# A change to a kernel

A Trainium2 kernel in raw Bass. Each change is traced through the code before it is run; then its result is given, and at the end why.

## The inputs

From the reference program:

~~~python
D_MODEL = 1024
BATCH = 1
SEQ = 512
DEPTH = 4
N_MIXERS = 3
N_HEADS = 16
HEAD_DIM = 64
Q_DIM = N_HEADS * HEAD_DIM
N_KV_HEADS = 4
GQA_GROUP = N_HEADS // N_KV_HEADS
WINDOW = 128
BLOCK = 128
GMLP_WIDTH = D_MODEL
GMLP_CHUNK = 128
GMLP_GROUPS = 8
GMLP_GROUP_DIM = GMLP_WIDTH // GMLP_GROUPS
KV_RANK = 128
IDX_HEADS = 8
IDX_DIM = 64
TOPK_MAX = 256
REL_BUCKETS = 32
REL_MAX_DIST = 128
D_FF = 2816
CONV_WIDTH = 3
EPS = 1e-6
SWA_IN = (N_HEADS + 2 * N_KV_HEADS) * HEAD_DIM
DSA_SPLITS = (Q_DIM, Q_DIM + KV_RANK, Q_DIM + KV_RANK + IDX_HEADS * IDX_DIM, Q_DIM + KV_RANK + IDX_HEADS * IDX_DIM + IDX_DIM)
DSA_IN = DSA_SPLITS[3] + IDX_HEADS
kernel_name = 'hybrid_swa_gmlp_dsa_convffn'
~~~

The reference program's inputs, by name, type and shape:

~~~text
x: float32 [1, 512, 1024]
rel_bias: float32 [32, 16]
l0_norm_pre_mix: float32 [1024]
l0_norm_post_mix: float32 [1024]
l0_attn_w_in: float32 [1024, 1536]
l0_attn_sinks: float32 [16]
l0_attn_w_out: float32 [1024, 1024]
l0_norm_pre_ffn: float32 [1024]
l0_norm_post_ffn: float32 [1024]
l0_ffn_w_up: float32 [1024, 5632]
l0_ffn_conv_w: float32 [3, 5632]
l0_ffn_conv_b: float32 [5632]
l0_ffn_w_down: float32 [2816, 1024]
l1_norm_pre_mix: float32 [1024]
l1_norm_post_mix: float32 [1024]
l1_gmlp_w_in: float32 [1024, 2048]
l1_gmlp_ln_g: float32 [1024]
l1_gmlp_ln_b: float32 [1024]
l1_gmlp_w_s: float32 [8, 128, 128]
l1_gmlp_b_s: float32 [8, 128]
l1_gmlp_w_out: float32 [1024, 1024]
l1_norm_pre_ffn: float32 [1024]
l1_norm_post_ffn: float32 [1024]
l1_ffn_w_up: float32 [1024, 5632]
l1_ffn_conv_w: float32 [3, 5632]
l1_ffn_conv_b: float32 [5632]
l1_ffn_w_down: float32 [2816, 1024]
l2_norm_pre_mix: float32 [1024]
l2_norm_post_mix: float32 [1024]
l2_dsa_w_in: float32 [1024, 1736]
l2_dsa_kv_norm: float32 [128]
l2_dsa_kidx_norm: float32 [64]
l2_dsa_w_uk: float32 [128, 16, 64]
l2_dsa_w_uv: float32 [128, 16, 64]
l2_dsa_w_out: float32 [1024, 1024]
l2_norm_pre_ffn: float32 [1024]
l2_norm_post_ffn: float32 [1024]
l2_ffn_w_up: float32 [1024, 5632]
l2_ffn_conv_w: float32 [3, 5632]
l2_ffn_conv_b: float32 [5632]
l2_ffn_w_down: float32 [2816, 1024]
l3_norm_pre_mix: float32 [1024]
l3_norm_post_mix: float32 [1024]
l3_attn_w_in: float32 [1024, 1536]
l3_attn_sinks: float32 [16]
l3_attn_w_out: float32 [1024, 1024]
l3_norm_pre_ffn: float32 [1024]
l3_norm_post_ffn: float32 [1024]
l3_ffn_w_up: float32 [1024, 5632]
l3_ffn_conv_w: float32 [3, 5632]
l3_ffn_conv_b: float32 [5632]
l3_ffn_w_down: float32 [2816, 1024]
~~~

## The kernel

This version passes the check below. Parts that the changes do not touch are left out, as marked.

~~~python
import math
from contextlib import ExitStack
import numpy as np
import concourse.bass as bass
from concourse import mybir
P = 128
D = 1024
SEQ = 512
DEPTH = 4
KT = D // P
TT = SEQ // P
HEADS = 16
HD = 64
KV_HEADS = 4
PAIRS = HEADS // 2
FF = 2816
FFT = FF // P
# ... lines 18 to 23 left out
EPS = 1e-6
RING = 4
RAW = 4
AHEAD = RING
KINDS = [i % 3 for i in range(DEPTH)]
# ... lines 29 to 34 stand in the diff
BASE = [sum(LAYER_SLABS[:i]) for i in range(DEPTH)]
DOWN = [b + n - DOWN_SLOTS for b, n in zip(BASE, LAYER_SLABS)]
SLABS = sum(LAYER_SLABS)
UNITS = PAIRS * TT
DOUBLES = UNITS // 2
# ... lines 40 to 56 left out
        tables.append(rows)
    return np.concatenate(tables, axis=1)
def build(nc, slabs, x_in, gains, conv, sinks, rel_bias, onehot, wsT, ln_g, ln_b, b_s, kv_g, kidx_g, out):
    f32, f32r, bf16 = mybir.dt.float32, mybir.dt.float32r, mybir.dt.bfloat16
    ALU = mybir.AluOpType
# ... lines 62 to 67 stand in the diff
            return ctx.enter_context(nc.sbuf_tensor(name, shape, dt))
        def sem(name):
            return ctx.enter_context(nc.semaphore(name))
# ... lines 71 to 77 stand in the diff
        act = sb("act", [P, 24, SEQ])
        act_r = nc.alloc_sbuf_tensor_at("act_r", [P, 24, SEQ], f32r, offset=act_at)
        a_hi = sb("a_hi", [P, 2, SEQ], f32r)
        a_lo = sb("a_lo", [P, 2, SEQ], f32r)
        vbuf = sb("vbuf", [P, TT, D])
        work_at = nc.sbuf_base
        work = sb("work", [P, 4, D])
        work_r = nc.alloc_sbuf_tensor_at("work_r", [P, 4, D], f32r, offset=work_at)
        bias_at = nc.sbuf_base
        bias = sb("bias", [P, HEADS, 2 * P])
        bias_r = nc.alloc_sbuf_tensor_at("bias_r", [P, HEADS, 2 * P], f32r, offset=bias_at)
        g_post_at = nc.sbuf_base
        g_post = sb("g_post", [P, D])
        g_post_r = nc.alloc_sbuf_tensor_at("g_post_r", [P, D], f32r, offset=g_post_at)
        g_pre_at = nc.sbuf_base
# ... lines 93 to 98 stand in the diff
        sink_sb = sb("sink_sb", [P, 2, HEADS])
        nsink = sb("nsink", [P, 2, HEADS])
        kv_gain = sb("kv_gain", [P, P])
        kidx_gain = sb("kidx_gain", [P, HD])
        rb_sb = sb("rb_sb", [BUCKETS, HEADS])
        ss = sb("ss", [P, 16])
        ms = sb("ms", [P, 16])
# ... lines 106 to 116 left out
        ps = ctx.enter_context(nc.psum_tensor("ps", [P, 8, SEQ], f32))
        raw_in = [sem(f"raw_in{r}") for r in range(RAW)]
        hi_made = sem("hi_made")
        lo_made = sem("lo_made")
# ... lines 121 to 123 left out
        w_used = sem("w_used")
        x_loaded = [sem(f"x_loaded{t}") for t in range(TT)]
        consts_in = sem("consts_in")
# ... lines 127 to 147 left out
        xn_made = sem("xn_made")
        xn_T = sem("xn_T")
        h_hi_made = sem("h_hi_made")
        h_made = sem("h_made")
        tap2 = sem("tap2")
        tap1 = sem("tap1")
        tap0 = sem("tap0")
        silu_done = sem("silu_done")
        gated = sem("gated")
        a_hi_made = sem("a_hi_made")
        a_made = sem("a_made")
        s_made = sem("s_made")
# ... lines 160 to 165 stand in the diff
        op_lo = sem("op_lo")
        t1_hi = sem("t1_hi")
        t1_lo = sem("t1_lo")
        s1_hi = sem("s1_hi")
# ... lines 170 to 245 left out
        EXTRA = 3
        AFTER_POOL = {}
        for L in ATT:
            if KINDS[L] == 2:
                AFTER_POOL[BASE[L]] = BASE[L] + 20
        EARLY = 4
        SQUARES = TT + 2 * TT * (2 * DEPTH - 1) + TT - 1
        EARLY_TILES = {}
        for L, (b, kind) in enumerate(zip(BASE, KINDS)):
# ... lines 255 to 259 left out
        flat_bias = bias.rearrange("p h s -> p (h s)")
# ... lines 261 to 270 left out
        def made(c):
            return c + 1 - EARLY * passed(c) - STEPS * sum(n + FFT + STEPS <= c for n in DOWN)
        def raw_slot(c):
            return (made(c) - 1) % RAW
        def raw_count(c):
            return 16 * ((made(c) - 1) // RAW + 1)
        def dram(c):
            L = max(i for i in range(DEPTH) if BASE[i] <= c)
            c -= (DOWN_SLOTS - FFT) * L
            n = DOWN[L] - (DOWN_SLOTS - FFT) * L
            return n + 2 * (c - n - FFT - STEPS) + 1 if c >= n + FFT else c
# ... lines 282 to 301 left out
        HALF = SEQ // 2
        def quarters(j):
            return [flat_act[:, 2 * SEQ * j + HALF * q:2 * SEQ * j + HALF * (q + 1)] for q in range(4)]
        def s1_place(j):
            return flat_bias[:, 3 * SEQ + HALF * j:3 * SEQ + HALF * (j + 1)] if j < STEPS - 1 else flat_act[:, 0:HALF]
        def pa_place(j):
            return flat_vbuf[:, SEQ * j:SEQ * (j + 1)] if j < 8 else flat_bias[:, SEQ * (j - 8):SEQ * (j - 7)]
# ... lines 309 to 325 left out
        def s1_parts(j):
            if j < S1_AHEAD:
                start = 3 * SEQ + HALF * j
                return work_r[:, 2 + j // 4, HALF * (j % 4):HALF * (j % 4 + 1)], \
                    bias_r.rearrange("p h s -> p (h s)")[:, start:start + HALF]
            q = j - S1_AHEAD
            return h_hi[:, q, 0:HALF], h_lo[:, q, 0:HALF]
        def pa_parts(j):
            r = j % PA_RING
# ... lines 335 to 340 stand in the diff
            return act[:, 17 + 2 * i, :]
        def u3_place(i):
            return act[:, 13 + 2 * i, :]
        def t1_slot(L, j):
            return DOWN[L] + FFT + j
        def second_slot(L, j):
            return DOWN[L] + FFT + STEPS + j
# ... lines 348 to 407 left out
        def _(sp):
# ... lines 409 to 419 left out
            def ring(c, i=0):
                sp.wait_ge(lo_made, 4 * i + (made(c) - RAW))
                sp.dma_start(raw[:, raw_slot(c), :], slabs[4 * i + dram(c)]).then_inc(raw_in[raw_slot(c)], 16)
            def ring_slabs(first, end):
                loops = (end - first) // RAW
                with sp.Fori(0, loops) as i:
                    for r in range(RAW):
                        ring(first + r, i)
                for c in range(first + RAW * loops, end):
                    ring(c)
            def early_slabs(n):
                sets = passed(n) - 1
                if sets:
                    sp.wait_ge(early_lo, EARLY * sets)
                if n in BASE:
                    sp.wait_ge(t1_lo, STEPS * BASE.index(n))
                for j in range(EARLY):
                    sp.dma_start(early_raw(n + j), slabs[dram(n + j)]).then_inc(early_in[j], 16)
            for L, kind in enumerate(KINDS):
                n1 = BASE[L] + IN_SLABS[kind] + OUT_SLABS
# ... lines 440 to 444 left out
                else:
                    if L == 0:
                        ring_slabs(EARLY, EARLY + RAW)
                        sp.wait_ge(rows_out, 32)
                        sp.dma_start(bias[:, :, :], bias_dram[0]).then_inc(bias_in, 16)
                        ring_slabs(EARLY + RAW, EARLY + 2 * RAW)
                        sp.dma_start(conv_sb[:, :, :, :], conv).then_inc(consts_in, 16)
                        sp.dma_start(kv_gain[:, :], kv_g.partition_broadcast(P)).then_inc(consts_in, 16)
                        sp.dma_start(kidx_gain[:, :], kidx_g.partition_broadcast(P)).then_inc(consts_in, 16)
                    ring_slabs(BASE[L] + EARLY + (2 * RAW if L == 0 else 0), n1)
                    if kind == 0:
                        sp.wait_ge(sw_added, 2 * DOUBLES * (ATT[L] // 2 + 1))
# ... lines 457 to 463 stand in the diff
                    ring(second_slot(L, j))
            sp.wait_ge(x_new, TT * 2 * DEPTH + 1)
            sp.dma_start(out[0, toks(TT - 1), SEQ:D], x[:, TT - 1, SEQ:D]).then_inc(out_done, 16)
            sp.wait_ge(out_done, 16 * (TT + 1))
        @block.gpsimd
        def _(pool):
# ... lines 470 to 484 left out
            def swa_probs(L):
# ... lines 486 to 491 left out
                def part(d):
# ... lines 493 to 521 left out
            def at_probs(n):
                for d in range(DOUBLES):
                    pool.wait_ge(at_recip, d + 1)
                    for i, b in enumerate(at_tiles(d)):
                        j, probs = 2 * (d % 2) + i, at_scored(d, i)
                        pool.tensor_tensor(probs, probs, rden[:, j, :].unsqueeze(2).to_broadcast([P, 2, (b + 1) * P]),
                                           ALU.mult).then_inc(at_norm, 1)
                    if d in (5, 7):
                        split_lo(n + 16 + d // 2, n + 17 + d // 2)
            def split_lo(n, end):
                pool.wait_ge(lo_made, made(n) - 1)
                for c in range(n, end):
# ... lines 534 to 552 stand in the diff
                    pool.wait_ge(op_lo, STEPS * L + j + 1)
                    pool.dma_start(t1_place(j), even[:, 0:SEQ]).then_inc(t1_first, 16)
                    pool.wait_ge(t1_first, t1_count(L, j))
                    pool.dma_start(t1_place(j), even[:, SEQ:D], accum_op=ALU.add).then_inc(t1_in, 16)
            for L, kind in enumerate(KINDS):
                if kind == 1:
# ... lines 559 to 563 left out
                if kind == 2:
# ... lines 565 to 568 left out
                                           pattern=[[-1, P]], channel_multiplier=1).then_inc(isc_causal, 1)
                    split_lo(BASE[L] + 8, BASE[L] + 14)
                    mask_bias(ATT[L])
                    split_lo(BASE[L] + 14, BASE[L] + 18)
                if kind == 0:
# ... lines 574 to 580 stand in the diff
            squares = [0]
            def split_hi(c, i=0):
                if isinstance(i, int):
                    c, i = c + 4 * i, 0
                    if c >= SLABS:
                        return
                sc.wait_ge(raw_in[raw_slot(c)], 64 // RAW * i + raw_count(c))
                if made(c) > RING:
                    sc.wait_ge(w_used, 4 * i + (c - (RING + EARLY if early(c - RING) else RING) + 1))
                if isinstance(i, int) and summed(c):
                    L = max(k for k in range(DEPTH) if DOWN[k] <= c)
                    j, odd = divmod(c - DOWN[L], 2)
                    sc.wait_ge(t_made, t_count(L, j, 3 + odd))
                sc.activation(w_hi[:, c % RING, :], raw[:, raw_slot(c), :], ACT.Copy).then_inc(hi_made, 1)
            def split_early(c):
                n = max(b for b in EARLY_TILES if b <= c)
                sc.wait_ge(early_in[c - n], 16 * passed(n))
                sc.activation(weight(0, c), early_raw(c), ACT.Copy).then_inc(early_hi, 1)
# ... lines 599 to 616 left out
            def norm_steps(k, n):
                post = k > 0
                def root(places, source, column, done):
# ... lines 620 to 624 left out
                    sc.activation(rt[:, column:column + 1], ss[:, column:column + 1], ACT.Sqrt,
                                  bias=eps[:, 0:1], scale=1.0 / D).then_inc(done, 1)
# ... lines 627 to 843 left out
            def dsa_in(L):
# ... lines 845 to 880 left out
                def evac_q(m, used):
                    sc.wait_ge(w_used, used)
                    sc.activation(act[:, Q_AT + m, :], ps[:, 4 + m % 4, :], ACT.Copy, scale=HD ** -0.5).then_inc(q_ev, 1)
                    split_hi(used - 1 + AHEAD)
                evac_q(0, n + 7)
                for o in range(16):
# ... lines 887 to 891 left out
                    sc.activation(dst, ps[:, o % 4, :], ACT.Copy).then_inc(kvp_ev, 1)
# ... lines 893 to 896 left out
            def ffn_up(L, n0):
                def tap(c, i, e):
                    n = 4 * i + (n0 + 2 * c)
                    sc.wait_ge(w_used, n + e + 1)
                    if not e and not (isinstance(i, int) and i == 0):
                        sc.wait_ge(gated, 2 * i + (FFT * L + c - 1))
                    sc.wait_ge(consts_in, 16 * EXTRA)
# ... lines 904 to 909 stand in the diff
                def pair(c, i=0):
                    tap(c, i, 0)
                    tap(c, i, 1)
# ... lines 913 to 925 stand in the diff
                operand(L, 1)
                pair(1, end - 1)
                s1(L, 4)
                s1(L, 5)
                operand(L, 2)
                s1(L, 6)
# ... lines 932 to 943 left out
            def operand(L, j):
# ... lines 945 to 953 left out
            def s1(L, j):
# ... lines 955 to 959 left out
            def ffn_down(L, k):
# ... lines 961 to 963 left out
                def t1(j):
                    slot = t1_slot(L, j)
# ... lines 966 to 973 left out
                def pa(j):
# ... lines 975 to 977 left out
                    hi, _ = pa_parts(j)
# ... lines 979 to 1060 left out
            for L, kind in enumerate(KINDS):
# ... lines 1062 to 1078 left out
                n1 = n0 + IN_SLABS[kind]
# ... lines 1080 to 1090 left out
        def _(ve):
            def split_lo(c, i=0):
                if isinstance(i, int):
                    c, i = c + 4 * i, 0
                    if c >= SLABS:
                        return
                if c in AFTER_POOL.values() and isinstance(i, int) and i == 0:
                    ve.wait_ge(lo_made, made(c) - 1)
                ve.wait_ge(hi_made, 4 * i + made(c))
                ve.tensor_tensor(w_lo[:, c % RING, :], raw[:, raw_slot(c), :], w_hi[:, c % RING, :].bitcast(f32),
                                 ALU.subtract).then_inc(lo_made, 1)
            def split_early(c):
                ve.wait_ge(early_hi, early_made(c))
                ve.tensor_tensor(weight(1, c), early_raw(c), weight(0, c).bitcast(f32),
                                 ALU.subtract).then_inc(early_lo, 1)
            def norm_steps(k):
                p0, q0 = TT * (k - 1), TT * k
                if k == 0:
                    ve.wait_ge(gains_in, 16)
                else:
                    ve.wait_ge(gains_in, 32 * k + (16 if k < 2 * DEPTH else 0))
                def y(t):
                    ve.wait_ge(post_rt, p0 + t + 1)
# ... lines 1114 to 1119 stand in the diff
                def add(t):
                    ve.wait_ge(post_y, p0 + t + 1)
                    ve.tensor_tensor(x[:, t, :], x[:, t, :], work[:, 0, :], ALU.add).then_inc(x_new, 1)
                def norm(t):
# ... lines 1124 to 1128 left out
                    ve.scalar_tensor_tensor(work[:, 2 + t % 2, :], x[:, t, :], rinv[:, 4 + t:5 + t], g_pre[:, :],
                                            ALU.mult, ALU.mult).then_inc(xn_made, 1)
                def lo(t):
                    ve.wait_ge(h_hi_made, q0 + t + 1)
                    ve.tensor_tensor(h_lo[:, :, toks(t)], ps[:, 2 * t:2 * t + 2, :].rearrange(
                        "p a (k t) -> p (a k) t", t=P), h_hi[:, :, toks(t)].bitcast(f32), ALU.subtract).then_inc(h_made, 1)
                def last_tile():
                    t = TT - 1
                    ve.wait_ge(squared, SQUARES + 1)
                    ve.tensor_scalar(ms[:, t:t + 1], ss[:, t:t + 1], 1.0 / D, EPS, ALU.mult, ALU.add).then_inc(tail_ms, 1)
                    ve.wait_ge(x_new, p0 + t)
                    for half in range(2):
                        ve.wait_ge(squared, SQUARES + 1 + half)
                        cols = slice(half * SEQ, (half + 1) * SEQ)
                        ve.tensor_tensor(work[:, 0, cols], ps[:, 2 * t + half, :], g_post[:, cols], ALU.mult).then_inc(tail_z, 1)
# ... lines 1144 to 1152 left out
            def norms(k, n):
                y, add, norm, lo, last_tile = norm_steps(k)
# ... lines 1155 to 1162 left out
            def down(n0, tiles, a0, first=False):
                def a_part(c, i=0):
                    hi, lo = input_places(c, tiles)
# ... lines 1166 to 1188 left out
            def attention(L):
                n, a = BASE[L], ATT[L]
                nw = n + IN_SLABS[2]
                def scored(d, i):
# ... lines 1193 to 1198 left out
                    if tail:
                        for e in range(2):
                            ve.tensor_tensor_reduce(
                                places[:, e, 0:tail], ps[:, 2 * i + e, 0:tail], mask[:, b - 1, 0:tail],
                                scale=-1.0, scalar=3.0e38, op0=ALU.add, op1=ALU.min,
                                accum_out=mx[:, j, e:e + 1]).then_inc(at_tail, 1)
                    for e in range(2):
# ... lines 1206 to 1208 left out
                        last = ve.tensor_tensor_reduce(
                            places[:, e, tail:w], ps[:, 2 * i + e, tail:w], bias[:, h, near - (w - tail):near],
                            scale=-1.0, scalar=mx[:, j, e:e + 1] if tail else 3.0e38, op0=ALU.add, op1=ALU.min,
# ... lines 1212 to 1390 left out
            def dsa_in(L):
# ... lines 1392 to 1445 left out
                for b in reversed(range(1, TT)):
                    ve.wait_ge(top_rep, (rounds - 1) * (TT - 1) + b)
                    ve.tensor_scalar(mask[:, b - 1, 0:(b + 1) * P], act[:, SC_AT + b - 1, 0:(b + 1) * P],
                                     0.5 * (FUTURE + TAKEN), MASKED, ALU.is_gt, ALU.mult).then_inc(mask_made, 1)
            def ffn_up(L, n0):
                def taps(c, i):
                    par = c % 2
                    u0 = 4 * i + (UP_SLABS * L + 2 * c)
                    for tap, done, before, sh in ((1, tap1, tap2, 1), (0, tap0, tap1, 2)):
                        for e in range(2):
                            y = work[:, par, e * SEQ + sh:(e + 1) * SEQ]
                            t = 4 * i + (2 * c + e)
# ... lines 1458 to 1463 stand in the diff
                    ve.tensor_tensor(act[:, 2 * i + c, :], work[:, c % 2, 0:SEQ], work[:, c % 2, SEQ:D],
                                     ALU.mult).then_inc(gated, 1)
                def pair(c, i=0):
                    taps(c, i)
# ... lines 1468 to 1479 stand in the diff
                s1(L, 1)
                first_sum(L, 0)
                s1(L, 2)
                s1(L, 3)
                operand(L, 1)
# ... lines 1485 to 1509 left out
            def s1(L, j):
                hi, lo = s1_parts(j)
                ve.wait_ge(s1_hi, STEPS * L + j + 1)
                ve.tensor_tensor(lo, s1_place(j), hi.bitcast(f32), ALU.subtract).then_inc(s1_lo, 1)
            def operand(L, j):
                hi, lo = op_parts(j)
                ve.wait_ge(op_hi, STEPS * L + j + 1)
                ve.tensor_tensor(lo, act[:, 2 * j:2 * j + 2, :], hi.bitcast(f32), ALU.subtract).then_inc(op_lo, 1)
            def first_sum(L, j):
                even = DOWN[L] + 2 * j
                b11, b12 = raw[:, raw_slot(even), 0:SEQ], raw[:, raw_slot(even), SEQ:D]
# ... lines 1521 to 1524 left out
            def odd_sum(L, j):
                even, odd = DOWN[L] + 2 * j, DOWN[L] + 2 * j + 1
                b12, b22 = raw[:, raw_slot(even), SEQ:D], raw[:, raw_slot(odd), SEQ:D]
                ve.wait_ge(raw_in[raw_slot(odd)], raw_count(odd))
                ve.tensor_tensor(b22, b22, b12, ALU.subtract).then_inc(t_made, 1)
            def next_sum(L, j):
                even, odd = DOWN[L] + 2 * j, DOWN[L] + 2 * j + 1
                b11, b12 = raw[:, raw_slot(even), 0:SEQ], raw[:, raw_slot(even), SEQ:D]
# ... lines 1533 to 1535 left out
            def last_sum(L, j):
                even, odd = DOWN[L] + 2 * j, DOWN[L] + 2 * j + 1
                b21, t2 = raw[:, raw_slot(odd), 0:SEQ], raw[:, raw_slot(even), SEQ:D]
                ve.wait_ge(t_made, t_count(L, j, 3))
                ve.tensor_tensor(b21, b21, t2, ALU.add).then_inc(t_made, 1)
            def ffn_down(L, k):
                n0, n = DOWN[L], DOWN[L] + DOWN_SLOTS
                def t1(j):
                    slot = t1_slot(L, j)
# ... lines 1545 to 1551 left out
                def pa(j):
                    hi, lo = pa_parts(j)
# ... lines 1554 to 1566 left out
                def c12(i):
                    ve.wait_ge(m_done, (TT - 1) * (k - 1) + i + 1)
                    ve.tensor_tensor(ps[:, 5 + 2 * i, :], ps[:, 2 * i + 1, :], p1_place(i), ALU.subtract).then_inc(c12_made, 1)
                def c22(i):
                    ve.wait_ge(c21_made, 2 * L + i + 1)
                    ve.wait_ge(c12_made, 2 * L + i + 1)
                    ve.tensor_tensor(ps[:, 2 * i + 1, :], ps[:, 2 * i + 1, :], d_place(i), ALU.subtract).then_inc(c22_made, 1)
# ... lines 1574 to 1683 left out
        def _(pe):
            def forward(c, i, bank, part=range(KT), cols=slice(0, SEQ)):
                s = c % RING
                if part[0] == 0:
                    pe.wait_ge(lo_made, 4 * i + made(c))
                for k in part:
                    hi, lo = w_hi[:, s, k * P:(k + 1) * P], w_lo[:, s, k * P:(k + 1) * P]
                    pe.matmul(ps[:, bank, cols], hi, h_hi[:, k, cols], start=k == 0, stop=False)
                    pe.matmul(ps[:, bank, cols], hi, h_lo[:, k, cols], start=False, stop=False)
                    last = pe.matmul(ps[:, bank, cols], lo, h_hi[:, k, cols], start=False, stop=k == KT - 1)
                if part[-1] == KT - 1:
                    last.then_inc(w_used, 1)
# ... lines 1696 to 2078 left out
            def dsa_in(L):
# ... lines 2080 to 2127 left out
                for m in range(1, PAIRS - 1):
# ... lines 2129 to 2131 left out
                        pe.wait_ge(q_ev, PAIRS * a + m - 3)
                    forward(n + 8 + m, 0, 4 + m % 4)
            def ffn_up(L, n0):
                def pair(c, i=0):
                    par = c % 2
# ... lines 2137 to 2145 stand in the diff
                def product(bank, parts, at, slot, cols, begin, end, onto=False):
                    hi, lo = parts
                    s = slot % RING
                    pe.matmul(ps[:, bank, :], hi[at], w_hi[:, s, cols], start=begin, stop=False, skip_group_check=onto)
                    pe.matmul(ps[:, bank, :], hi[at], w_lo[:, s, cols], start=False, stop=False, skip_group_check=onto)
                    return pe.matmul(ps[:, bank, :], lo[at], w_hi[:, s, cols], start=False, stop=end, skip_group_check=onto)
# ... lines 2152 to 2157 left out
                def p7(j, i):
                    return product(5 + 2 * i, op_parts(j), (slice(None), 0, tile(i)), n0 + 2 * j + 1, high, j == 0, j == STEPS - 1)
                def p4(j, i):
                    return product(2 * i, op_parts(j), (slice(None), 1, tile(i)), n0 + 2 * j + 1, low, j == 0, j == STEPS - 1)
# ... lines 2162 to 2165 left out
                def p3(j, i):
                    return product(5 + 2 * i, pa_parts(j), (slice(None), 1, tile(i)), second_slot(L, j), high, False, j == STEPS - 1, True)
# ... lines 2168 to 2203 left out
                for i in range(2):
                    p1(j, i).then_inc(p1_done, 1)
                    done = p6(j, i)
# ... lines 2207 to 2295 left out
    def forward(w):
        n = w.shape[1] // P
        return list(w.reshape(KT, P, n, P).transpose(2, 1, 0, 3).reshape(n, P, D))
# ... lines 2299 to 2301 left out
    slabs = []
    for L, kind in enumerate(KINDS):
# ... lines 2304 to 2324 left out
    for L in range(DEPTH):
        gains += [get[f"l{L}_{n}"] for n in ("norm_pre_mix", "norm_post_mix", "norm_pre_ffn", "norm_post_ffn")]
    conv = []
    for L in range(DEPTH):
# ... lines 2329 to 2347 left out
~~~

## The check

Each version is built for the chip and then run in the instruction-level simulator with its race detector on. The run must end, and the outputs must be finite and agree with the reference within bounds. A version can fail by a data race, a semaphore race, a deadlock, NaN or inf, wrong values, a read of memory that it has not written, or a refusal by the build. The simulator fills memory that was never written with NaN and refuses most reads of bytes that still belong to an earlier tile. The race detector takes semaphore waits and drains, with what follows from them, as order. Queue order serves between TensorE's matmuls and transposes, except in the row-tile case below; on another engine it does not order a compute instruction's write after an earlier compute instruction's read, whatever the distance. It also counts as data races, when nothing orders them, two engines on one PSUM bank and 32-partition quadrant, reads included; two matmuls from different row tiles of one tiling mode into one bank and quadrant; and two Pool instructions in which different Q7 cores both read or both write the same 16 partitions, the cores being counted from each operand's start partition. A wait on an engine's compute instruction covers its earlier compute instructions. Most reads of SBUF or PSUM bytes last written under another tensor's name are refused, padding included.

## Change 1, to the kernel above

~~~diff
--- before.py
+++ after.py
@@ -29,6 +29,7 @@
 IN_SLABS = {0: 12, 1: 16, 2: 16}
 OUT_SLABS = D // P
 UP_SLABS = 2 * FFT
+FAST, FAST_END = 4, 18
 STEPS = FFT // 2
 DOWN_SLOTS = FFT + 2 * STEPS
 LAYER_SLABS = [IN_SLABS[k] + OUT_SLABS + UP_SLABS + DOWN_SLOTS for k in KINDS]
@@ -62,6 +63,7 @@
     ACT = mybir.ActivationFunctionType
     AX = mybir.AxisListType
     bias_dram = [nc.dram_tensor(f"bias_dram{t}", [P, HEADS, 2 * P], f32, kind="Internal").ap() for t in range(2)]
+    x_dram = nc.dram_tensor("x_dram", [TT, P, D], f32, kind="Internal").ap()
     bias_rows = nc.dram_tensor("bias_rows", [HEADS, 2 * REV], f32, kind="Internal").ap()
     with ExitStack() as ctx:
         def sb(name, shape, dt=f32):
@@ -71,7 +73,9 @@
         raw = sb("raw", [P, RAW, D])
         w_hi = sb("w_hi", [P, RING, D], f32r)
         w_lo = sb("w_lo", [P, RING, D], f32r)
+        x_at = nc.sbuf_base
         x = sb("x", [P, TT, D])
+        x_r = nc.alloc_sbuf_tensor_at("x_r", [P, TT, D], f32r, offset=x_at)
         h_hi = sb("h_hi", [P, KT, SEQ], f32r)
         h_lo = sb("h_lo", [P, KT, SEQ], f32r)
         act_at = nc.sbuf_base
@@ -93,6 +97,7 @@
         g_pre = sb("g_pre", [P, D])
         g_pre_r = nc.alloc_sbuf_tensor_at("g_pre_r", [P, D], f32r, offset=g_pre_at)
         conv_sb = sb("conv_sb", [P, DEPTH, UP_SLABS, 4])
+        conv_neg = sb("conv_neg", [P, DEPTH, FAST_END - FAST, 3])
         ident = sb("ident", [P, P])
         ident16 = sb("ident16", [P, P], bf16)
         same_tile = sb("same_tile", [P, P])
@@ -160,6 +165,21 @@
         s_last = sem("s_last")
         kept_last = sem("kept_last")
         t_made = sem("t_made")
+        neg_made = sem("neg_made")
+        x_out = sem("x_out")
+        x_back = sem("x_back")
+        in_sum = sem("in_sum")
+        in_hi = sem("in_hi")
+        in_lo = sem("in_lo")
+        x1_in = sem("x1_in")
+        x3_in = sem("x3_in")
+        x4_in = sem("x4_in")
+        up_hi = sem("up_hi")
+        up_lo = sem("up_lo")
+        up_x2 = sem("up_x2")
+        up_mm = sem("up_mm")
+        up_copy = sem("up_copy")
+        up_c = sem("up_c")
         t1_first = sem("t1_first")
         t1_in = sem("t1_in")
         op_hi = sem("op_hi")
@@ -335,6 +355,31 @@
             if r < 4:
                 return h_hi[:, 2 * r:2 * r + 2, HALF:SEQ], h_lo[:, 2 * r:2 * r + 2, HALF:SEQ]
             return (part[:, r - 4, :].rearrange("p (a b) -> p a b", a=2) for part in (a_hi, a_lo))
+        def fast(L, q):
+            return (FAST_END - FAST) * L + q - FAST
+        def up_slab(L, q, e=0):
+            return BASE[L] + IN_SLABS[KINDS[L]] + OUT_SLABS + 2 * q + e
+        def up_bank(q, e):
+            return 2 * (q % 4) + e
+        def kept_sum(q, n):
+            start = 3 * HALF * (q % 2) + HALF * n
+            return flat_bias[:, start:start + HALF]
+        def up_parts(q, name):
+            if name == "x4":
+                return a_hi[:, q % 2, :], a_lo[:, q % 2, :]
+            slot, half = {"a11": (0, 0), "a12": (0, 1), "x1": (1 + 2 * (q % 2), 0), "a22": (1 + 2 * (q % 2), 1),
+                          "x3": (2, 0), "x2": (2, 1)}[name]
+            return tuple(part[:, slot, SEQ * half:SEQ * (half + 1)] for part in (w_hi, w_lo))
+        def h_quarter(ks, ts):
+            return tuple(part[:, KT // 2 * ks:KT // 2 * (ks + 1), HALF * ts:HALF * (ts + 1)] for part in (h_hi, h_lo))
+        def in_parts(n):
+            pair = ((g_post_r[:, :], g_pre_r[:, :]), (x_r[:, 0, :], x_r[:, 1, :]),
+                    (work_r[:, 2, :], work_r[:, 3, :]), (x_r[:, 2, :], x_r[:, 3, :]))[n]
+            return tuple(part.rearrange("p (k t) -> p k t", t=HALF) for part in pair)
+        def whole(ks, ts):
+            return vbuf.rearrange("p t d -> p (t d)").rearrange("p (k t) -> p k t", t=SEQ)[
+                :, KT // 2 * ks:KT // 2 * (ks + 1), HALF * ts:HALF * (ts + 1)]
+        IN_PLACES = (0, 0), (0, 1), (1, 1), (1, 0)
         def p1_place(i):
             return act[:, 5 + 2 * i, :]
         def d_place(i):
@@ -457,7 +502,14 @@
                     else:
                         sp.wait_ge(at_added, 2 * DOUBLES)
                     early_slabs(n1)
-                ring_slabs(n1 + EARLY, DOWN[L] + FFT)
+                ring_slabs(n1 + EARLY, up_slab(L, FAST + 2))
+                for q in range(FAST, FAST_END):
+                    even = up_slab(L, q + 2)
+                    sp.wait_ge(x4_in, 16 * (fast(L, q) + 1))
+                    sp.wait_ge(up_lo, 3 * fast(L, q) + 3)
+                    sp.dma_start(raw[:, raw_slot(even), :], slabs[dram(even)]).then_inc(raw_in[raw_slot(even)], 16)
+                    ring(even + 1)
+                ring_slabs(up_slab(L, FAST_END + 2), DOWN[L] + FFT)
                 for j in range(STEPS):
                     if j == RAW and L + 1 < DEPTH:
                         early_slabs(n2)
@@ -534,19 +586,46 @@
                     pool.wait_ge(hi_made, made(c))
                     pool.tensor_tensor(w_lo[:, c % RING, :], raw[:, raw_slot(c), :], w_hi[:, c % RING, :].bitcast(f32),
                                        ALU.subtract).then_inc(lo_made, 1)
-            def down_sums(L):
-                for j in range(STEPS - 1):
-                    a21, a11, a22, a12 = quarters(j)
-                    s1, kept, s4 = s1_place(j), pa_place(j)[:, 0:HALF], pa_place(j)[:, HALF:SEQ]
-                    done = 5 * ((STEPS - 1) * L + j)
+            def down_sums(L, j, half):
+                a21, a11, a22, a12 = quarters(j)
+                s1, kept, s4 = s1_place(j), pa_place(j)[:, 0:HALF], pa_place(j)[:, HALF:SEQ]
+                done = 5 * ((STEPS - 1) * L + j)
+                if half == 0:
                     pool.wait_ge(gated, FFT * L + 2 * j + 2)
+                    if j == 0:
+                        pool.wait_ge(in_lo, 4 * (L + 1))
                     pool.tensor_tensor(s1, a21, a22, ALU.add).then_inc(s_made, 1)
                     pool.tensor_copy(kept, a12).then_inc(s_made, 1)
                     pool.tensor_tensor(a21, a11, a21, ALU.subtract).then_inc(s_made, 1)
+                else:
                     pool.wait_ge(s_made, done + 2)
                     pool.tensor_tensor(a12, s1, a11, ALU.subtract).then_inc(s_made, 1)
                     pool.wait_ge(s_made, done + 4)
                     pool.tensor_tensor(s4, kept, a12, ALU.subtract).then_inc(s_made, 1)
+            def up_sums(L):
+                def x1(q):
+                    even = up_slab(L, q)
+                    slot = raw_slot(even)
+                    pool.wait_ge(raw_in[slot], raw_count(even))
+                    pool.dma_start(raw[:, slot, 0:SEQ], slabs[dram(even)][:, SEQ:D], accum_op=ALU.add).then_inc(x1_in, 16)
+                def x3_x4(q):
+                    even = up_slab(L, q)
+                    row2, row1 = raw_slot(even), raw_slot(even + 1)
+                    pool.wait_ge(up_x2, fast(L, q) + 1)
+                    pool.dma_start(raw[:, row1, 0:SEQ], slabs[dram(even)][:, 0:SEQ], accum_op=ALU.add).then_inc(x3_in, 16)
+                    pool.dma_start(raw[:, row1, SEQ:D], raw[:, row2, 0:SEQ], accum_op=ALU.add).then_inc(x4_in, 16)
+                x1(FAST)
+                x1(FAST + 1)
+                halves = 0
+                for q in range(FAST, FAST_END):
+                    x3_x4(q)
+                    if q > FAST:
+                        down_sums(L, halves // 2, halves % 2)
+                        halves += 1
+                    if q + 2 < FAST_END:
+                        x1(q + 2)
+                for half in range(halves, 2 * (STEPS - 1)):
+                    down_sums(L, half // 2, half % 2)
             def first_sums(L):
                 for j in range(T1_DMA, STEPS):
                     even = slabs[dram(DOWN[L] + 2 * j)]
@@ -574,7 +653,7 @@
                     swa_probs(L)
                 elif kind == 2:
                     at_probs(BASE[L])
-                down_sums(L)
+                up_sums(L)
                 first_sums(L)
         @block.scalar
         def _(sc):
@@ -904,6 +983,77 @@
                     t = 4 * i + (2 * c + e)
                     sc.activation(work[:, c % 2, e * SEQ:(e + 1) * SEQ], ps[:, 2 * (c % 2) + e, :], ACT.Identity,
                                   bias=conv_sb[:, L, t, 3:4], scale=conv_sb[:, L, t, 2:3]).then_inc(tap2, 1)
+                def fast_tap(q, e):
+                    sc.wait_ge(up_c, 3 * fast(L, q) + 2 + e)
+                    if not e:
+                        sc.wait_ge(gated, FFT * L + q - 1)
+                    sc.wait_ge(neg_made, 1)
+                    scale = conv_sb[:, L, 2 * q + 1, 2:3] if e else conv_neg[:, L, q - FAST, 2:3]
+                    sc.activation(work[:, q % 2, e * SEQ:(e + 1) * SEQ], ps[:, up_bank(q, e), :], ACT.Identity,
+                                  bias=conv_sb[:, L, 2 * q + e, 3:4], scale=scale).then_inc(tap2, 1)
+                def copy(q, n):
+                    sc.wait_ge(up_mm, 5 * fast(L, q) + (1, 3, 5)[n])
+                    if q >= FAST + 2:
+                        sc.wait_ge(up_c, 3 * fast(L, q - 2) + (1, 3, 2)[n])
+                    sc.activation(kept_sum(q, n), ps[:, up_bank(q, 0), 0:HALF], ACT.Copy).then_inc(up_copy, 1)
+                def part_hi(q, name):
+                    even = up_slab(L, q)
+                    row2, row1 = raw_slot(even), raw_slot(even + 1)
+                    if name == "x1":
+                        sc.wait_ge(x1_in, 16 * (fast(L, q) + 1))
+                        sc.wait_ge(w_used, up_slab(L, q - 2) + (1 if q >= FAST + 2 else 2))
+                        s = 1 + 2 * (q % 2)
+                        sc.activation(w_hi[:, s, :], raw[:, row2, :], ACT.Copy).then_inc(up_hi, 1)
+                    elif name == "a11":
+                        sc.wait_ge(raw_in[row1], raw_count(even + 1))
+                        if q > FAST:
+                            sc.wait_ge(up_mm, 5 * fast(L, q - 1) + 2)
+                        else:
+                            sc.wait_ge(w_used, up_slab(L, q - 2) + 1)
+                        sc.activation(w_hi[:, 0, :], raw[:, row1, :], ACT.Copy).then_inc(up_hi, 1)
+                    elif name == "x2":
+                        sc.wait_ge(up_x2, fast(L, q) + 1)
+                        if q > FAST:
+                            sc.wait_ge(up_mm, 5 * fast(L, q - 1) + 3)
+                        else:
+                            sc.wait_ge(w_used, up_slab(L, q - 1) + 1)
+                        sc.activation(up_parts(q, name)[0], raw[:, row2, 0:SEQ], ACT.Copy).then_inc(up_hi, 1)
+                    elif name == "x3":
+                        sc.wait_ge(x3_in, 16 * (fast(L, q) + 1))
+                        if q > FAST:
+                            sc.wait_ge(up_mm, 5 * fast(L, q - 1) + 5)
+                        else:
+                            sc.wait_ge(w_used, up_slab(L, q - 1) + 1)
+                        sc.activation(up_parts(q, name)[0], raw[:, row1, 0:SEQ], ACT.Copy).then_inc(hi_made, 1)
+                    else:
+                        sc.wait_ge(x4_in, 16 * (fast(L, q) + 1))
+                        sc.wait_ge(w_used, up_slab(L, q - 2) + 2)
+                        sc.activation(up_parts(q, name)[0], raw[:, row1, SEQ:D], ACT.Copy).then_inc(hi_made, 1)
+                def in_high(n):
+                    sc.wait_ge(in_sum, 8 * L + 5 + n)
+                    sc.wait_ge(x_out, 16 * TT * (L + 1))
+                    hi, _ = in_parts(n)
+                    sc.activation(hi, whole(*IN_PLACES[n]), ACT.Copy).then_inc(in_hi, 1)
+                def period(q):
+                    if q > FAST:
+                        copy(q - 1, 2)
+                    copy(q, 0)
+                    if q + 1 < FAST_END:
+                        part_hi(q + 1, "x1")
+                        part_hi(q + 1, "a11")
+                    part_hi(q, "x3")
+                    part_hi(q, "x4")
+                    if q + 1 == FAST_END:
+                        split_hi(up_slab(L, q + 1))
+                        split_hi(up_slab(L, q + 1, 1))
+                    if q > FAST:
+                        fast_tap(q - 1, 0)
+                    copy(q, 1)
+                    if q + 1 < FAST_END:
+                        part_hi(q + 1, "x2")
+                    if q > FAST:
+                        silu((q - 1) % 2, (q - 1) // 2)
+                        fast_tap(q - 1, 1)
                 def silu(c, i):
                     sc.wait_ge(tap0, 4 * i + (UP_SLABS * L + 2 * c + 1))
                     sc.activation(work[:, c % 2, 0:SEQ], work[:, c % 2, 0:SEQ], ACT.Silu).then_inc(silu_done, 1)
@@ -913,13 +1063,36 @@
                     split_hi(n0 + 2 * c + AHEAD, i)
                     silu(c, i)
                     split_hi(n0 + 2 * c + 1 + AHEAD, i)
+                for t in range(TT):
+                    sc.wait_ge(xn_made, TT * (2 * L + 1) + t + 1)
+                    sc.dma_start(x_dram[t], x[:, t, :]).then_inc(x_out, 16)
                 end = FFT // 2 - 1
-                for c in range(2):
-                    pair(c)
-                with sc.Fori(1, end - 1) as i:
-                    for c in range(2):
-                        pair(c, i)
+                pair(0)
+                pair(1)
+                for n in range(4):
+                    in_high(n)
+                tap(0, 1, 0)
+                tap(0, 1, 1)
+                part_hi(FAST, "x1")
+                silu(0, 1)
+                part_hi(FAST, "a11")
+                tap(1, 1, 0)
+                part_hi(FAST, "x2")
+                tap(1, 1, 1)
+                silu(1, 1)
+                for q in range(FAST, FAST_END):
+                    period(q)
+                q = FAST_END - 1
+                copy(q, 2)
+                fast_tap(q, 0)
+                split_hi(up_slab(L, q + 2))
+                silu(q % 2, q // 2)
+                split_hi(up_slab(L, q + 2, 1))
+                fast_tap(q, 1)
                 pair(0, end - 1)
+                sc.wait_ge(w_used, up_slab(L, FAST_END))
+                for t in range(TT):
+                    sc.dma_start(x[:, t, :], x_dram[t]).then_inc(x_back, 16)
                 operand(L, 0)
                 for j in range(4):
                     s1(L, j)
@@ -1114,6 +1287,8 @@
                     ve.reciprocal(rinv[:, t:t + 1], rt[:, t:t + 1]).then_inc(post_r, 1)
                     if t > 0:
                         ve.wait_ge(x_new, p0 + t)
+                    elif k > 0 and k % 2 == 0:
+                        ve.wait_ge(x_back, 8 * TT * k)
                     ve.wait_ge(post_r, p0 + t + 1)
                     ve.scalar_tensor_tensor(two(work[:, 0, :]), ps[:, 2 * t:2 * t + 2, :], rinv[:, t:t + 1],
                                             two(g_post[:, :]), ALU.mult, ALU.mult).then_inc(post_y, 1)
@@ -1458,6 +1633,94 @@
                             ve.wait_ge(before, u0 + e + 1)
                             ve.scalar_tensor_tensor(y, ps[:, 2 * par + e, 0:SEQ - sh], conv_sb[:, L, t, tap:tap + 1], y,
                                                     ALU.mult, ALU.add).then_inc(done, 1)
+                def fast_taps(q, e):
+                    u = UP_SLABS * L + 2 * q + e + 1
+                    for tap, done, earlier, sh in ((1, tap1, tap2, 1), (0, tap0, tap1, 2)):
+                        y = work[:, q % 2, e * SEQ + sh:(e + 1) * SEQ]
+                        scale = conv_sb[:, L, 2 * q + 1, tap:tap + 1] if e else conv_neg[:, L, q - FAST, tap:tap + 1]
+                        ve.wait_ge(earlier, u)
+                        ve.scalar_tensor_tensor(y, ps[:, up_bank(q, e), 0:SEQ - sh], scale, y,
+                                                ALU.mult, ALU.add).then_inc(done, 1)
+                def c11(q):
+                    o = ps[:, up_bank(q, 1), 0:HALF]
+                    ve.wait_ge(up_mm, 5 * fast(L, q) + 4)
+                    ve.wait_ge(up_copy, 3 * fast(L, q) + 1)
+                    ve.tensor_tensor(o, o, kept_sum(q, 0), ALU.add).then_inc(up_c, 1)
+                def c22(q):
+                    ve.wait_ge(up_copy, 3 * fast(L, q) + 3)
+                    ve.wait_ge(w_used, up_slab(L, q) + 1)
+                    ve.tensor_tensor(ps[:, up_bank(q, 0), HALF:SEQ], ps[:, up_bank(q, 1), HALF:SEQ], kept_sum(q, 2), ALU.add)                      .then_inc(up_c, 1)
+                def c12(q):
+                    o = ps[:, up_bank(q, 1), HALF:SEQ]
+                    ve.wait_ge(up_c, 3 * fast(L, q) + 2)
+                    ve.wait_ge(w_used, up_slab(L, q) + 2)
+                    ve.tensor_tensor(o, o, kept_sum(q, 1), ALU.add).then_inc(up_c, 1)
+                def part_lo(q, name):
+                    even = up_slab(L, q)
+                    row2, row1 = raw_slot(even), raw_slot(even + 1)
+                    if name in ("x1", "a11"):
+                        s, row = (1 + 2 * (q % 2), row2) if name == "x1" else (0, row1)
+                        ve.wait_ge(up_hi, 3 * fast(L, q) + (1 if name == "x1" else 2))
+                        ve.tensor_tensor(w_lo[:, s, :], raw[:, row, :], w_hi[:, s, :].bitcast(f32),
+                                         ALU.subtract).then_inc(up_lo, 1)
+                        return
+                    hi, lo = up_parts(q, name)
+                    source = raw[:, row1, SEQ:D] if name == "x4" else raw[:, row1 if name == "x3" else row2, 0:SEQ]
+                    if name == "x2":
+                        ve.wait_ge(up_hi, 3 * fast(L, q) + 3)
+                        ve.tensor_tensor(lo, source, hi.bitcast(f32), ALU.subtract).then_inc(up_lo, 1)
+                    else:
+                        ve.wait_ge(hi_made, made(even + (name == "x4")))
+                        ve.tensor_tensor(lo, source, hi.bitcast(f32), ALU.subtract).then_inc(lo_made, 1)
+                def x2(q):
+                    even = up_slab(L, q)
+                    row2, row1 = raw_slot(even), raw_slot(even + 1)
+                    ve.wait_ge(up_lo, 3 * fast(L, q) + 2)
+                    ve.tensor_tensor(raw[:, row2, 0:SEQ], raw[:, row2, 0:SEQ], raw[:, row1, 0:SEQ], ALU.add).then_inc(up_x2, 1)
+                def join(n):
+                    place = IN_PLACES[n]
+                    hi, lo = h_quarter(*place)
+                    ve.wait_ge(h_made, TT * (2 * L + 2))
+                    ve.tensor_tensor(whole(*place), hi.bitcast(f32), lo.bitcast(f32), ALU.add).then_inc(in_sum, 1)
+                def differ(n):
+                    b11, b12, b22, b21 = (whole(*place) for place in IN_PLACES)
+                    ve.wait_ge(in_sum, 8 * L + 4 + n)
+                    if n == 0:
+                        ve.tensor_tensor(b11, b11, b12, ALU.subtract).then_inc(in_sum, 1)
+                    elif n == 1:
+                        ve.tensor_tensor(b12, b22, b12, ALU.subtract).then_inc(in_sum, 1)
+                    elif n == 2:
+                        ve.scalar_tensor_tensor(b22, b11, -1.0, b22, ALU.mult, ALU.subtract).then_inc(in_sum, 1)
+                    else:
+                        ve.scalar_tensor_tensor(b21, b22, -1.0, b21, ALU.mult, ALU.subtract).then_inc(in_sum, 1)
+                def in_low(n):
+                    hi, lo = in_parts(n)
+                    ve.wait_ge(in_hi, 4 * L + n + 1)
+                    ve.tensor_tensor(lo, whole(*IN_PLACES[n]), hi.bitcast(f32), ALU.subtract).then_inc(in_lo, 1)
+                def period(q):
+                    if q > FAST + 1:
+                        fast_taps(q - 2, 1)
+                        gate((q - 2) % 2, (q - 2) // 2)
+                    if q > FAST:
+                        c11(q - 1)
+                    if q + 1 < FAST_END:
+                        part_lo(q + 1, "x1")
+                    if q > FAST:
+                        c22(q - 1)
+                    if q + 1 < FAST_END:
+                        part_lo(q + 1, "a11")
+                        x2(q + 1)
+                    part_lo(q, "x3")
+                    part_lo(q, "x4")
+                    if q + 1 == FAST_END:
+                        split_lo(up_slab(L, q + 1))
+                        split_lo(up_slab(L, q + 1, 1))
+                    if q > FAST:
+                        fast_taps(q - 1, 0)
+                    if q + 1 < FAST_END:
+                        part_lo(q + 1, "x2")
+                    if q > FAST:
+                        c12(q - 1)
                 def gate(c, i):
                     ve.wait_ge(silu_done, 2 * i + (FFT * L + c + 1))
                     ve.wait_ge(tap0, 4 * i + (UP_SLABS * L + 2 * c + 2))
@@ -1468,12 +1731,44 @@
                     split_lo(n0 + 2 * c + AHEAD, i)
                     gate(c, i)
                     split_lo(n0 + 2 * c + 1 + AHEAD, i)
+                if L == 0:
+                    ve.wait_ge(consts_in, 16 * EXTRA)
+                    ve.tensor_scalar(conv_neg[:, :, :, :], conv_sb.rearrange("p l (q e) f -> p l q e f", e=2)[
+                        :, :, FAST:FAST_END, 0, 0:3], -1.0, None, ALU.mult).then_inc(neg_made, 1)
                 end = FFT // 2 - 1
-                for c in range(2):
-                    pair(c)
-                with ve.Fori(1, end - 1) as i:
-                    for c in range(2):
-                        pair(c, i)
+                for n in range(4):
+                    join(n)
+                pair(0)
+                differ(0)
+                differ(1)
+                pair(1)
+                differ(2)
+                differ(3)
+                in_low(0)
+                in_low(1)
+                in_low(2)
+                taps(0, 1)
+                part_lo(FAST, "x1")
+                gate(0, 1)
+                part_lo(FAST, "a11")
+                x2(FAST)
+                in_low(3)
+                part_lo(FAST, "x2")
+                taps(1, 1)
+                gate(1, 1)
+                for q in range(FAST, FAST_END):
+                    period(q)
+                q = FAST_END - 1
+                fast_taps(q - 1, 1)
+                gate((q - 1) % 2, (q - 1) // 2)
+                c11(q)
+                c22(q)
+                split_lo(up_slab(L, q + 2))
+                fast_taps(q, 0)
+                split_lo(up_slab(L, q + 2, 1))
+                c12(q)
+                fast_taps(q, 1)
+                gate(q % 2, q // 2)
                 pair(0, end - 1)
                 operand(L, 0)
                 s1(L, 0)
@@ -2137,9 +2432,61 @@
                     pe.wait_ge(tap0, 4 * i + (UP_SLABS * L + 2 * c - 2))
                     forward(n0 + 2 * c, i, 2 * par)
                     forward(n0 + 2 * c + 1, i, 2 * par + 1)
-                with pe.Fori(1, FFT // 2) as i:
-                    for c in range(2):
-                        pair(c, i)
+                def product(q, e, half, name, operand, begin, onto=False):
+                    o = ps[:, up_bank(q, e), HALF * half:HALF * (half + 1)]
+                    (hi, lo), (b_hi, b_lo) = up_parts(q, name), operand
+                    for k in range(KT // 2):
+                        w = slice(k * P, (k + 1) * P)
+                        pe.matmul(o, hi[:, w], b_hi[:, k, :], start=begin and k == 0, stop=False, skip_group_check=onto)
+                        pe.matmul(o, hi[:, w], b_lo[:, k, :], start=False, stop=False, skip_group_check=onto)
+                        last = pe.matmul(o, lo[:, w], b_hi[:, k, :], start=False, stop=k == KT // 2 - 1, skip_group_check=onto)
+                    return last
+                def p1_p2(q):
+                    if q < FAST + 2:
+                        pe.wait_ge(tap0, UP_SLABS * L + 2 * (q - 2) + 2)
+                    elif q >= FAST + 4:
+                        pe.wait_ge(tap0, UP_SLABS * L + 2 * (q - 4) + 2)
+                    pe.wait_ge(up_lo, 3 * fast(L, q) + 2)
+                    product(q, 0, 0, "a11", h_quarter(0, 0), True).then_inc(up_mm, 1)
+                    product(q, 1, 0, "a12", h_quarter(1, 0), True).then_inc(up_mm, 1)
+                def p4(q):
+                    pe.wait_ge(up_copy, 3 * fast(L, q) + 3)
+                    pe.wait_ge(in_lo, 4 * L + 4)
+                    product(q, 0, 0, "a22", in_parts(3), False, True).then_inc(w_used, 1)
+                def p6_p5(q):
+                    pe.wait_ge(up_copy, 3 * fast(L, q) + 1)
+                    pe.wait_ge(up_lo, 3 * fast(L, q) + 3)
+                    pe.wait_ge(in_lo, 4 * L + 3)
+                    product(q, 0, 0, "x2", in_parts(2), False, True).then_inc(up_mm, 1)
+                    product(q, 1, 1, "x1", in_parts(0), True).then_inc(up_mm, 1)
+                def p3(q):
+                    pe.wait_ge(up_c, 3 * fast(L, q) + 2)
+                    pe.wait_ge(lo_made, made(up_slab(L, q, 1)))
+                    product(q, 1, 1, "x4", h_quarter(1, 1), False, True).then_inc(w_used, 1)
+                def p7(q):
+                    pe.wait_ge(up_copy, 3 * fast(L, q) + 2)
+                    pe.wait_ge(lo_made, made(up_slab(L, q)))
+                    product(q, 0, 0, "x3", in_parts(1), False, True).then_inc(up_mm, 1)
+                for c in range(2):
+                    pair(c, 1)
+                for q in range(FAST, FAST_END):
+                    p1_p2(q)
+                    if q > FAST:
+                        p4(q - 1)
+                    p6_p5(q)
+                    if q > FAST:
+                        p3(q - 1)
+                    p7(q)
+                n = up_slab(L, FAST_END)
+                pe.wait_ge(tap0, UP_SLABS * L + 2 * FAST_END - 2)
+                forward(n, 0, 0, range(0, 3))
+                p4(FAST_END - 1)
+                forward(n, 0, 0, range(3, 7))
+                p3(FAST_END - 1)
+                forward(n, 0, 0, range(7, KT))
+                forward(n + 1, 0, 1)
+                for c in range(FAST_END + 1, FFT):
+                    pair(c % 2, c // 2)
             def ffn_down(L, k):
                 n0 = DOWN[L]
                 low, high = slice(0, SEQ), slice(SEQ, D)
~~~

### Trace

1. Hunks in order.
   - Constants FAST=4, FAST_END=18. New DRAM `x_dram`. Alias `x_r` over `x`. `conv_neg` [P,4,14,3], 672 B per partition. Thirteen new semaphore names besides `neg_made` and `up_c`.
   - Place helpers over `w_hi`/`w_lo` slots, `a_hi`, `bias`, `vbuf`, `g_post_r`, `g_pre_r`, `x_r`, `work_r`.
   - SP: the ring becomes a per-q loop for pairs 6..19.
   - Pool: `down_sums` is split into halves; `up_sums` adds accumulating DMAs on `x1_in`, `x3_in`, `x4_in`.
   - ACT: `fast_tap`, `copy`, `part_hi`, `in_high`, `period`, and x DMAs out and back.
   - DVE: the `x_back` wait, `fast_taps`, `c11`/`c22`/`c12`, `part_lo`, `x2`, `join`, `differ`, `in_low`, `conv_neg`.
   - PE: seven half-size products per pair on banks 2*(q%4)+e.

2. Weight slots. `LAYER_SLABS` is 108 or 112, so `BASE` is a multiple of 4 and `up_slab(L,q)` takes slots 0,1 for even q and 2,3 for odd q. First trip: x1(4) writes slot 1 after w_used `up_slab(L,2)+2`, which used slot 1. a11(4) takes slot 0 after +1. x2(4) and x3(4) take slot 2 after `up_slab(L,3)+1`. x1(5) takes slot 3 after `up_slab(L,3)+2`. All match.

3. Middle trip q=10. `up_mm` counts p1, p2, p6, p5, p7 as 1..5. a11 waits on p2(9), x2 on p6(9), x3 on p7(9), and x1 on p4(8), which follows p5(8) in PE order. Each wait names the last reader of its slot.

4. Last trip q=17. `split_hi(up_slab(L,18))` writes slot 0 but waits on p4(16) through w_used; is a11(17) still being read? PE runs `p1_p2(17)` before `p4(16)`, and the Trainium skill's TensorE page says matmuls complete in program order, so the reads are over. Slot 1 waits on p3(16), after p5(16) and p4(16). Slots 2 and 3 wait on p4(17) and p3(17), after p7(17).

5. PSUM. Bank e=0 low receives p1, p6, p7, p4; each next product waits on an `up_copy` of 3f+1, 3f+2 or 3f+3, so ACT never reads while PE writes. c11 waits on `up_mm` +4, after p5 in the same bank; p3 waits on `up_c` +2, after c11 and c22. p5 starts with `begin` and clears the bank's bits, but p2 is finished. Bank reuse at q+4 waits on tap0 of both halves. No overlap appears.

6. Could the engines wait in a circle? ACT period(q) needs p1(q), p4(q-1) and p6(q). PE reaches p4(q-1) after `copy(q-1,2)`, which opens that ACT period. DVE gate(q-2) needs the tap and silu from ACT period(q-1). Pool's half at q needs gated at most q-3, already produced. No cycle shows.

7. `kept_sum` ends at element 1536 of `flat_bias`, where `s1_place` begins. `pa_place(8)` and `pa_place(9)` reuse 0..1023, but only after gated 18 or 20, behind every fast-pair read. `vbuf` is held until `in_lo` reaches 4(L+1) before Pool writes it.

8. `in_high` waits for all four `x_out` DMAs; `x_back` starts after w_used `up_slab(L,18)`, which follows the last read of `x_r`. The DVE wait `8*TT*k` at k=2 is 64, equal to four DMAs of 16. Four DMAs share the semaphore, but only the total is waited for. The reload of `g_post` and `g_pre` is in left-out lines.

9. Raw rows. SP overwrites row2 after x4_in and the x2 low part; row1 waits on lo_made for x4(q). The x3 DMA waits on `up_x2`, which follows the a11 reads on DVE. Data accesses hold if each DMA wait means its own DMA.

10. Does it? Pool runs `x1(FAST)` then `x1(FAST + 1)` with only `pool.wait_ge(raw_in[slot], raw_count(even))` in front of each. Both do `.then_inc(x1_in, 16)`. ACT's `part_hi(4,"x1")` waits for `x1_in >= 16` in layer 0, and x1(5) for 32.

11. Is x1(5) held behind x1(4) elsewhere? Row up_slab(0,5) loads through `ring`, which waits for lo_made of up_slab(0,3). That is made by `split_lo` in DVE `pair(1)`, before any fast part. Nothing there depends on x1(4) finishing, and Pool has no `x1_in` wait. Both accumulating DMAs may be in flight when ACT waits for 16.

12. Does the queue order them? The Trainium skill's DMA page says that two DMAs through one engine are not ordered, that the semaphore counts up to 16 independent engine completions, and that two in-flight DMAs on one semaphore can satisfy a wait before the first has landed. x1(5)'s increments can therefore help meet the wait meant for x1(4). The printed code elsewhere separates in-flight loads: `raw_in[r]`, `early_in[j]`, `x_loaded[t]`.

13. The pattern recurs. x1(q+2) is issued after raw_in of its row, which implies x4(q). At the end, x3_x4(17) waits only on `up_x2` of 17, which DVE makes in period(16) before the x3(16) low part; no x1 sits between them. So x3_in and x4_in can also have two DMAs open, and SP and ACT wait on their intermediate values.

14. The remaining operands are legal: c22 reads one PSUM and one SBUF tensor, Pool touches SBUF only, the accumulating DMAs are on Pool, and `conv_neg` is made before `neg_made` releases its readers.

15. Weighing. Slots, banks, counts and values trace through, and no deadlock shows. The fault met first is the shared `x1_in`, at the wait for 16 in layer 0: increments of two unordered DMAs can meet it. It is structural on every schedule, though it escapes if the detector takes one Pool queue's DMA completions as ordered. The forecast is a semaphore race.

Verdict before the run: it fails with a semaphore race (chance of passing: 38 in 100).

### Result

The version failed with a semaphore race.

~~~text
SemaphoreRace: Activation (I-2592) waits for semaphore $160 x1_in >= 16, which can be met by Pool (I-1232) (incremented it to 16) and also by Pool (I-1234) (incremented it to 32): on hardware the wait may pass after either.
~~~

## Trying a fix

Steps 10 to 13 already found this. I-1232 and I-1234 are `x1(FAST)` and `x1(FAST + 1)`; the Activation wait for 16 is in `part_hi(4, "x1")`. Each accumulating DMA must follow completion of its predecessor on its semaphore, for `x3_in` and `x4_in` too.

~~~diff
--- before.py
+++ after.py
@@ -608,4 +608,5 @@
                     slot = raw_slot(even)
                     pool.wait_ge(raw_in[slot], raw_count(even))
+                    pool.wait_ge(x1_in, 16 * fast(L, q))
                     pool.dma_start(raw[:, slot, 0:SEQ], slabs[dram(even)][:, SEQ:D], accum_op=ALU.add).then_inc(x1_in, 16)
                 def x3_x4(q):
@@ -613,5 +614,7 @@
                     row2, row1 = raw_slot(even), raw_slot(even + 1)
                     pool.wait_ge(up_x2, fast(L, q) + 1)
+                    pool.wait_ge(x3_in, 16 * fast(L, q))
                     pool.dma_start(raw[:, row1, 0:SEQ], slabs[dram(even)][:, 0:SEQ], accum_op=ALU.add).then_inc(x3_in, 16)
+                    pool.wait_ge(x4_in, 16 * fast(L, q))
                     pool.dma_start(raw[:, row1, SEQ:D], raw[:, row2, 0:SEQ], accum_op=ALU.add).then_inc(x4_in, 16)
                 x1(FAST)
~~~

Before DMA f on each semaphore, Pool waits for 16 * f, so every later increment follows the increments that an ACT or SP wait counted. The index `fast(L, q)` runs through the layers without a gap, and each new wait needs only DMAs already issued, so no circle arises. The open risk is a second fault that the first one hid, above all a reload of `g_post` or `bias` in left-out lines; the printed counts hold, so passing is likelier than not. Chance of passing: 72 in 100.

The patched version passed the check.

The run confirms that the check accepts the waits; the patched version was not run on a chip. It cures the fault, but gives up having two of these DMAs open on one semaphore, such as `x1(FAST)` and `x1(FAST + 1)`. No run tested the `x3_in` and `x4_in` hunk alone. The cause's "must follow completion of its predecessor" is too strong: an increment ordered after the wait that does not count it, or one on another semaphore, is safe too.

## Why change 1 failed

An increment that a wait did not count is safe if it is ordered after the wait or after the increments that the wait counted; here it was neither. The ground is in the Trainium skill's DMA page: engines finish independently, and a second DMA in flight can fill the count before the first has landed. Before the change these accumulating DMAs did not exist, and each raw row's load had its own `raw_in[r]`. On a chip ACT could copy a half-summed row, so harm is possible there; not run.

The trace in hindsight. The forecast before the first run was right, and steps 10 to 12 decided it.

Step 13 holds for `x3_in` and `x4_in`. No `x1` stands between `x3_x4(16)` and `x3_x4(17)`, so two DMAs could be open on each; the patched version waits for the earlier one there as well. The message names only `x1_in`, so that second fault was not shown by a run.

Step 8's reload of `g_post` and `g_pre` rested on left-out lines, and the failing run did not settle it; the patched version's pass does for the simulator.

To carry over. When a change issues several DMAs that increment one semaphore, check for each intermediate count that something waits for whether every increment that the wait does not count is ordered after that wait or after the increments that it counts. If one is ordered after neither, give each open DMA its own semaphore, or order the later DMA after that wait or after the earlier DMA's completion.
